# A change to a kernel

A Trainium2 kernel in raw Bass. Each change is traced through the code before it is run; then its result is given, and at the end why.

## The inputs

From the reference program:

~~~python
D_MODEL = 1024
BATCH = 1
SEQ = 256
DEPTH = 1
N_META = 16
BLK = 128
META_BLK = BLK
MLA_HEADS = 6
MLA_Q_RANK = 256
MLA_KV_RANK = 128
MLA_NOPE = 64
MLA_ROPE = 32
MLA_V = 64
ROPE_THETA = 10000.0
DIFF_HEADS = 4
DIFF_QK = 32
DIFF_V = 2 * DIFF_QK
SWA_HEADS = 6
SWA_KV_HEADS = 2
SWA_HD = 64
WINDOW = 128
REL_BUCKETS = 32
REL_MAX_DIST = 128
N_BIAS_HEADS = DIFF_HEADS + SWA_HEADS
D_FF = -(-(8 * D_MODEL) // (3 * 256)) * 256
NEG_INF = -1e30
IN_WIDTHS = (MLA_Q_RANK, MLA_KV_RANK, MLA_ROPE,
             DIFF_HEADS * 2 * DIFF_QK, DIFF_HEADS * 2 * DIFF_QK, DIFF_HEADS * DIFF_V,
             SWA_HEADS * SWA_HD, SWA_KV_HEADS * SWA_HD, SWA_KV_HEADS * SWA_HD)
D_IN = sum(IN_WIDTHS)
IN_OFFSETS = tuple(sum(IN_WIDTHS[:i + 1]) for i in range(len(IN_WIDTHS) - 1))
D_MIX = MLA_HEADS * MLA_V + DIFF_HEADS * DIFF_V + SWA_HEADS * SWA_HD
DN_HEADS = 8
DN_HEAD_DIM = 128
DN_W = DN_HEADS * DN_HEAD_DIM
DN_CONV = 4
DN_CHUNK = 64
NSA_HEADS = 16
NSA_GROUPS = 4
def setup_inputs(seed=0):
    out = dict(first_inputs(seed))
    for name, value in second_inputs(seed + 1).items():
        if name != "x":
            out[name + "_2"] = value
    return out
def setup_inputs(seed=0):
    import zlib
    import numpy as np
    out = dict(_drawn_inputs(seed))
    spreads = {}
    factors = {'attn_norm': 3.239,
     'mla_q_norm': 8.0,
     'mla_kv_norm': 8.0,
     'diff_lambda': 4.817,
     'diff_subln': 5.139,
     'swa_sinks': 22.869,
     'ffn_norm': 3.308,
     'norm_mix_2': 4.436,
     'dn_out_norm_2': 8.0,
     'nsa_q_norm_2': 8.0,
     'nsa_k_norm_cmp_2': 200.0,
     'nsa_k_norm_slc_2': 81.737,
     'nsa_k_norm_win_2': 92.607,
     'cmp_pos_k_2': 8.0,
     'cmp_pos_v_2': 29.24,
     'norm_mlp_2': 12.533}
    for name, (base, spread) in spreads.items():
        noise = np.random.default_rng([zlib.crc32(name.encode()), seed]).standard_normal(out[name].shape)
        drawn = base * np.exp(spread * noise) if base else spread * noise
        out[name] = __import__('jax').numpy.asarray(drawn.astype(out[name].dtype))
    for name, factor in factors.items():
        out[name] = (out[name] * factor).astype(out[name].dtype)
    return out
~~~

## The kernel

This version passes the check below. Parts that the changes do not touch are left out, as marked.

~~~python
import math
from contextlib import ExitStack
import numpy as np
import concourse.bass as bass
from concourse import mybir
F32 = mybir.dt.float32
I32 = mybir.dt.int32
F32R = mybir.dt.float32r
ALU = mybir.AluOpType
ACT = mybir.ActivationFunctionType
AXX = mybir.AxisListType.X
P = 128
D = 1024
KD = D // P
SEQ = 256
TT = SEQ // P
# ... lines 17 to 29 left out
NSH, NSG, ND = 16, 4, 64
# ... lines 31 to 87 left out
PIECES = list(WIDTHS)
WHOLE = {n for n in PIECES if n.split(".")[0] in ("mla", "cmp")}
BY_POOL = {n for n in PIECES if "." in n and n.split(".")[0] in ("dv1", "dq0", "dq1", "z0", "z1")}
INDEX = {n: i for i, n in enumerate(PIECES)}
# ... lines 92 to 100 left out
def build(nc, consts, params, weights, x, meta, out, line_dram):
    ctx = ExitStack()
    with ctx:
# ... lines 104 to 106 left out
        def sem(name):
            if name not in sems:
                sems[name] = ctx.enter_context(nc.semaphore(name))
            return sems[name]
# ... lines 111 to 115 left out
        X = sb("X", [P, TT, D])
        hT = sb("hT", [P, 2, KD, ALL], F32R)
        ones = sb("ones", [P, P])
        st = sb("st", [P, 192])
# ... lines 120 to 143 left out
        def both(start, tiles, width):
            assert start + 2 * tiles * width <= ARENA
            return arena_r[:, start:start + 2 * tiles * width].rearrange("p (s k n) -> p s k n", s=2, k=tiles)
        KM = 4 * ALL
        one = lay(0, [("Xm", D), ("Xn", TT * D), ("Xnm", D), ("cT", 3 * ALL), ("cnT", 3 * ALL), ("sqT", 3 * ALL),
# ... lines 149 to 151 left out
        end = sum(w for w in [D, TT * D, D, 12 * ALL, MH * SEQ, MH * ALL, 2 * SEQ, 2 * ALL, 3 * SEQ, ALL, 3 * 768,
                              DH * ALL, SH * 144, SH * ALL, 4 * ALL])
        att1 = lay(end, [("S", 2 * KM), ("PTm", 2 * 512), ("final", D), ("causal", ALL)])
        att1 |= lay(0, [("PT", 2 * 4 * SEQ), ("y", TT * D)])
        yT = both(4096, KD, SEQ)
        ffn1 = lay(0, [("Xn", TT * D), ("sg", 4 * SEQ), ("v", 4 * SEQ)])
        aT = both(8192, FT1, SEQ)
        two = lay(0, [("Xn", TT * D)])
        nsa = lay(0, [("PT", 2 * 4 * SEQ), ("Q", TT * D), ("qT", KD * SEQ), ("ksw", TT * 512), ("KT", 4 * SEQ),
                      ("VV", TT * 512), ("blk", 2 * 16 * 60), ("alibi", NSH * SEQ), ("cv", 3 * NH2 * SEQ),
                      ("Z", TT * D), ("O", TT * D)])
        nsa["S"] = nsa["Q"]
        nsa["PTm"] = nsa["ksw"]
        dn = lay(0, [("Kt", 2048), ("KnT", 2048), ("Vb", 2048), ("DT", 2048), ("QKD", 2048), ("LT", 2048), ("Xi", 2048),
                     ("level", LEVELS * P)])
        dn["M"] = nsa["cv"][:, 0:2048]
        dn["Yi"] = nsa["cv"][:, 2048:4096]
        dnp = nsa
# ... lines 170 to 173 left out
        junk3 = [arena[:, at:at + TT * D].rearrange("p (t n) -> p t n", t=TT) for at in (4096, end)]
# ... lines 175 to 180 left out
        def bank_of(name):
            return psum[:, jobs[name][0], :]
        job_piece = {}
        keep_ahead = {}
        def full(eng, name):
            if eng in keep_ahead:
                keep_ahead[eng](job_piece[name] + AHEAD)
            b, n = jobs[name]
            eng.wait_ge(bank_full[b], n + 1)
# ... lines 190 to 197 left out
        def signal(ins, name, by=1):
            ins.then_inc(sem(name), by)
            counts[name] = counts.get(name, 0) + by
            return counts[name]
        piece_used = {}
        def used_up(eng, name):
            after = piece_used[name]
# ... lines 205 to 209 left out
        def loaded(eng, name):
            i = INDEX[name]
# ... lines 212 to 220 left out
        def groups_one():
            got = []
            for qt in range(TT):
                keys = META + P * (qt + 1)
                for name, hs in [("mla", range(0, 4)), ("mla", range(4, 6)), ("dif", range(0, 2)), ("dif", range(2, 4)),
                                 ("swa", range(0, 4)), ("swa", range(4, 6))]:
                    got.append(dict(kind=name, qt=qt, hs=list(hs), keys=keys, meta=META, tiles=qt + 1,
                                    name=f"{name}{qt}_{hs[0]}"))
            return got
        def groups_two():
            got = []
            for qt in range(TT):
                for g in range(NSG):
                    hs = list(range(4 * g, 4 * g + 4))
                    got.append(dict(kind="cmp", qt=qt, hs=hs, keys=NC, meta=NC, tiles=0, name=f"cmp{qt}_{g}"))
                    for kind in ("slc", "win"):
                        got.append(dict(kind=kind, qt=qt, hs=hs, keys=P * (qt + 1), meta=0, tiles=qt + 1,
                                        name=f"{kind}{qt}_{g}"))
# ... lines 239 to 247 stand in the diff
                n_maps = 0
            g["maps"] = [(h, c) for h in g["hs"] for c in range(2)] if g["kind"] == "dif" else [(h, 0) for h in g["hs"]]
            g["first"] = n_maps
# ... lines 251 to 258 left out
        def heads_v(g, h):
# ... lines 260 to 266 left out
            V = nsa["VV"].rearrange("p (t n) -> p t n", t=TT)
            return [V[:, t, off:off + 64] for t in range(TT)], None
        def heads_qk(g, h, c):
# ... lines 270 to 282 left out
            q = nsa["qT"].rearrange("p (h n) -> p h n", h=KD)[r:r + 64, h % 8, qs]
# ... lines 284 to 286 left out
            return q, nsa["KT"].rearrange("p (h n) -> p h n", h=4)[r:r + 64, slot, ks]
        def map_bias(g, h):
# ... lines 289 to 296 left out
            return nsa["alibi"].rearrange("p (h n) -> p h n", h=NSH)[:, h, P * (1 - g["qt"]):2 * P]
        def slabs(g):
            own, width = (att1, ALL) if g["kind"] in ("mla", "dif", "swa") else (nsa, SEQ)
            par_ = g["i"] % 2
            S = own["S"].rearrange("p (b m n) -> p b m n", b=2, m=4)[:, par_]
            PT = own["PT"].rearrange("p (b m n) -> p b m n", b=2, m=4)[:, par_]
# ... lines 303 to 316 left out
        kcn = nsa["O"][0:16, 0:256]
# ... lines 318 to 323 left out
        def last_turn(g):
            per = 512 // (P * g["tiles"]) if g["tiles"] else 0
# ... lines 326 to 328 left out
        def _(pe):
            mm = nc.tensor.matmul
            taken = [1 - AHEAD]
            def opened(name, bank=None):
                if bank is None:
                    bank = turn[0] % turn[1]
                    turn[0] += 1
                if used[bank]:
                    pe.wait_ge(bank_free[bank], used[bank])
                jobs[name] = (bank, used[bank])
                used[bank] += 1
                return psum[:, bank, :]
            def closed(ins, name):
                ins.then_inc(bank_full[jobs[name][0]], 1)
                job_piece[name] = taken[0]
            def whole(name):
                taken[0] = INDEX[name.split(".")[0] + ".0"]
                return loaded(pe, name)
            def split(name):
                taken[0] = INDEX[name] + 1
                pe.wait_ge(sem("split_pool" if name in BY_POOL else "split_vector"), TURN[name])
                return split_slot(name)
            def done_with(name, last):
                piece_used[name] = ("piece_used", signal(last, "piece_used"))
            def three(ps, stationary, moving, start, stop):
                (a, b), (c, d) = stationary, moving
                mm(ps, a, c, start=start, stop=False)
                mm(ps, a, d, start=False, stop=False)
                return mm(ps, b, c, start=False, stop=stop)
# ... lines 358 to 361 left out
            def transposes_of(src, name_of, gain_tiles=KD, meta=None):
                for k in range(gain_tiles):
                    name = name_of(k)
                    ps = opened(name)
# ... lines 366 to 407 left out
            def turned(g):
# ... lines 409 to 415 left out
                if g["meta"]:
                    name = f"tm_{g['name']}"
                    ps = opened(name)
                    for n in range(nm):
                        last = nc.tensor.transpose(ps[0:g["meta"], P * n:P * n + P], E[:, probs_slot(g, n), 0:g["meta"]], ident)
                    closed(last, name)
                per = 512 // (P * g["tiles"]) if g["tiles"] else 0
                for n in range(nm if per else 0):
                    name = f"tt_{g['name']}_{n // per}"
                    if n % per == 0:
                        ps = opened(name)
                    for t in range(g["tiles"]):
                        at = P * ((n % per) * g["tiles"] + t)
                        last = nc.tensor.transpose(ps[:, at:at + P], E[:, probs_slot(g, n), g["meta"] + P * t:g["meta"] + P * t + P],
                                                   ident)
                    if n % per == per - 1 or n == nm - 1:
                        closed(last, name)
            def weighted(g):
# ... lines 434 to 438 left out
                if g["tiles"]:
                    per = 512 // (P * g["tiles"])
                    for j in range((nm + per - 1) // per):
                        freed(pe, f"tt_{g['name']}_{j}")
                ps = opened(name)
                for n, h in enumerate(g["hs"]):
                    vt, vm = heads_v(g, h)
                    o = ps[:, 64 * n:64 * n + 64]
                    if g["meta"]:
                        last = mm(o, PTm[0:g["meta"], P * n:P * n + P], vm, start=True, stop=g["tiles"] == 0)
                    for t in range(g["tiles"]):
                        at = P * (n * g["tiles"] + t)
                        flat = PT.rearrange("p m n -> p (m n)")
                        last = mm(o, flat[:, at:at + P], vt[t], start=(t == 0 and not g["meta"]),
                                  stop=(t == g["tiles"] - 1))
                closed(last, name)
# ... lines 455 to 470 left out
            for v in range(2):
                if v == 0:
                    pe.wait_ge(sem("relneg"), 1)
                ps = opened(f"line{v}")
                oh = cst("onehot").rearrange("p (v n) -> p v n", v=2)
                a = PARAM["rel"][0]
                closed(mm(ps[0:BH, 0:LINE], pbuf[0:33, a:a + BH], oh[0:33, v, :], start=True, stop=True), f"line{v}")
            def latent_sums():
                pe.wait_ge(sem("ones"), 1)
                ps = opened("lat_q")
# ... lines 481 to 483 left out
                closed(mm(ps[:, 0:ALL], ones[:, :], sq[:, 1, :], start=False, stop=True), "lat_q")
                ps = opened("lat_kv")
                closed(mm(ps[:, 0:ALL], ones[:, :], sq[:, 2, :], start=True, stop=True), "lat_kv")
            real = slice(META, ALL)
            every = slice(0, ALL)
            for what in FEATURES1:
                name = "p1_" + what
                ps = opened(name)
                cols = real if what[:2] in ("dq", "sq") else every
                w = ALL if cols is every else SEQ
                closed(feature_product("in1_" + what, cols, ps[:, 0:w]), name)
                piece_used["in1_" + what] = name
                if what == "dq1":
# ... lines 497 to 504 left out
            for h in range(MH):
                ps = opened(f"mq_{h}")
# ... lines 507 to 510 left out
                closed(last, f"mq_{h}")
                ps = opened(f"mk_{h}")
                closed(mm(ps[0:64, 0:ALL], wk[:, h, :], cn[:, 2, :], start=True, stop=True), f"mk_{h}")
            for t in range(-1, TT):
                name = f"mv_{t}"
                ps = opened(name)
                m, cols = (META, slice(0, META)) if t < 0 else (P, slice(META + P * t, META + P * t + P))
                closed(mm(ps[0:m, 0:384], cn[:, 2, cols], wv, start=True, stop=True), name)
            piece_used["mla.0"] = piece_used["mla.1"] = piece_used["mla.2"] = "mv_1"
# ... lines 520 to 529 left out
            tiles2 = [slice(P * t, P * t + P) for t in range(TT)]
            for nh in range(2):
                token_products(f"out1_{nh}", [(f"o1_{nh}_{t}", tiles2[t]) for t in range(TT)], yT)
            def norm_turn(tag, count, src):
                pe.wait_ge(sem(tag), count)
                pe.wait_ge(sem(tag + "_act"), 1)
                transposes_of(src, lambda k: f"{tag}_{k}")
            norm_turn("norm2", 1, ffn1["Xn"].rearrange("p (t n) -> p t n", t=TT))
# ... lines 538 to 559 stand in the diff
            def hidden2(f0, nf):
                pe.wait_ge(sem("hidden2"), (f0 + nf) // 2)
            for f in range(FT1):
                name = f"gu_{f}"
                ps = opened(name)
                done_with(f"gate.{f}", feature_product(f"gate.{f}", tok, ps[:, 0:SEQ]))
                closed(feature_product(f"up1.{f}", tok, ps[:, SEQ:2 * SEQ]), name)
                piece_used[f"up1.{f}"] = name
# ... lines 568 to 572 left out
            def two_tokens(uname, tag, acts=hT):
                token_products(uname, [(f"{tag}_{t}", tiles2[t]) for t in range(TT)], acts)
            w = [half.rearrange("p (k n) -> p k n", k=KD) for half in split("small.0")]
            for t in range(TT):
                ps = opened(f"small_{t}")
                for k in range(KD):
                    need(k)
                    last = three(ps[:, 0:64], [hT[:, s, k, tiles2[t]] for s in range(2)], [h[:, k, :] for h in w],
                                 k == 0, k == KD - 1)
                closed(last, f"small_{t}")
            piece_used["small.0"] = "small_1"
            def feature_pair(uname, n, name):
                ps = opened(name)
                for j in range(2):
                    piece = f"{uname}.{2 * n + j}"
                    last = feature_product(piece, tok, ps[:, SEQ * j:SEQ * j + SEQ])
                    if j == 0:
                        done_with(piece, last)
                closed(last, name)
                piece_used[piece] = name
# ... lines 593 to 600 left out
            two_tokens("ksw", "nk")
            u = [whole(f"cmp.{n}").rearrange("p (l n) -> p l n", n=P) for n in range(4)]
            blk = nsa["blk"].rearrange("p (s l n) -> p s l n", s=2, l=16)
            freed(pe, "kvc_0")
            freed(pe, "kvc_1")
            ps = opened("hid")
# ... lines 607 to 609 left out
            closed(last, "hid")
            for n in range(4):
                piece_used[f"cmp.{n}"] = "hid"
            two_tokens("vsw", "nv")
            freed(pe, "hid")
            ps = opened("kvc2")
# ... lines 616 to 620 left out
            closed(last, "kvc2")
            for n in range(2):
                conv_half("k", 0, 0, n)
            Q = nsa["Q"].rearrange("p (t n) -> p t n", t=TT)
            pe.wait_ge(sem("nq_norm"), 2)
            for k in range(KD):
                name = f"nqT_{k}"
                ps = opened(name)
                for t in range(TT):
                    last = nc.tensor.transpose(ps[:, P * t:P * t + P], Q[:, t, P * k:P * k + P], ident)
                closed(last, name)
            for n in range(2):
                conv_half("k", 0, 4, n)
            ps = opened("kcT")
            pe.wait_ge(sem("kc_norm"), 1)
            for s in range(2):
                last = nc.tensor.transpose(ps[:, 16 * s:16 * s + NC], kcn[0:NC, P * s:P * s + P], ident[0:NC, 0:NC])
            closed(last, "kcT")
            ksw = nsa["ksw"].rearrange("p (t n) -> p t n", t=TT)
            pe.wait_ge(sem("nk_norm"), 2)
            for b in range(2):
                name = f"nkT_{b}"
                ps = opened(name)
                for s in range(2):
                    for t in range(TT):
                        src = ksw[:, t, 256 * b + P * s:256 * b + P * s + P]
                        at = SEQ * s + P * t
                        last = nc.tensor.transpose(ps[:, at:at + P], src, ident)
                closed(last, name)
            for what in EARLY:
                conv_half(*what)
# ... lines 652 to 659 left out
            extra = {i: [lambda w=what: conv_half(*w)] for i, what in zip(FILL, FILLERS)}
            attention(G2, extra)
            cv = dnp["cv"].rearrange("p (w h n) -> p w h n", w=3, h=NH2)
            def cv_turn(w, tag):
                for t in range(TT):
                    for q in range(2):
                        name = f"{tag}_{t}_{q}"
                        ps = opened(name)
                        for n in range(GH):
                            last = nc.tensor.transpose(ps[:, P * n:P * n + P], cv[:, w, GH * q + n, P * t:P * t + P], ident)
                        closed(last, name)
# ... lines 671 to 676 left out
            ps = opened("gc")
            for t in range(TT):
                mm(ps[:, 8 * t:8 * t + 8], cst("upper"), gl[:, t, :], start=True, stop=True)
            closed(mm(ps[:, 16:24], ones[:, :], gl[:, 0, :], start=True, stop=True), "gc")
# ... lines 681 to 688 left out
            Kt = dn["Kt"].rearrange("p (t h n) -> p t h n", t=TT, h=NH2)
# ... lines 690 to 702 left out
            for t, q in pairs:
                for what in ("qk", "kk", "br"):
                    name = f"{what}_{t}_{q}"
                    ps = opened(name)
                    for n in range(GH):
                        h = GH * q + n
                        c = slice(P * t, P * t + P)
                        if what == "br":
                            last = mm(ps[:, P * n:P * n + P], be[:, t, h:h + 1].to_broadcast([P, P]), ident,
                                      start=True, stop=True)
                        else:
                            rhs = cv[:, 2, h, c] if what == "qk" else KnT[:, h, c]
                            last = mm(ps[:, P * n:P * n + P], KnT[:, h, c], rhs, start=True, stop=True)
                    closed(last, name)
            Xi = dn["Xi"].rearrange("p (g n) -> p g n", g=4)
            Yi = dn["Yi"].rearrange("p (g n) -> p g n", g=4)
            M = dn["M"].rearrange("p (g n) -> p g n", g=4)
            LTk = dn["DT"].rearrange("p (g n) -> p g n", g=4)
            for g in range(4):
                name = f"x0_{g}"
                ps = opened(name)
# ... lines 724 to 726 left out
                closed(last, name)
            for lv in range(1, LEVELS):
                for g in range(4):
                    name = f"m{lv}_{g}"
                    ps = opened(name)
# ... lines 732 to 739 left out
                    closed(last, name)
                for g in range(4):
                    freed(pe, f"m{lv}_{g}")
                    for what in (["dx", "dy"] if lv < LEVELS - 1 else ["dy"]):
                        name = f"{what}{lv}_{g}"
                        ps = opened(name)
                        if what == "dy" and lv > 1:
                            freed(pe, f"dy{lv - 1}_{g}")
                        if what == "dx" and lv > 1:
                            freed(pe, f"dy{lv - 1}_{g}")
                        for n in range(GH):
                            s = slice(P * n, P * n + P)
                            a, b = (Yi, M) if what == "dx" else (M, Yi)
                            last = mm(ps[:, s], a[:, g, s], b[:, g, s], start=True, stop=True)
                        closed(last, name)
# ... lines 755 to 759 left out
            def heads_job(name, q, lhs, rhs):
                ps = opened(name)
# ... lines 762 to 764 left out
                closed(last, name)
            for t in range(TT):
# ... lines 767 to 773 left out
                for q in range(2):
                    freed(pe, f"vn_{t}_{q}")
                    if t == 0:
                        pe.wait_ge(sem("vne"), q + 1)
                        heads_job(f"s1_{q}", q, lambda h: Kt[:, 0, h, :], lambda h: VN[:, 1, h, :])
# ... lines 779 to 784 left out
            Onsa = nsa["O"].rearrange("p (t n) -> p t n", t=TT)
# ... lines 786 to 800 left out
            for n in range(8):
                for j in (2 * n, 2 * n + 1):
                    name = f"up_{j}"
                    ps = opened(name)
                    done_with(f"up2.{2 * j}", feature_product(f"up2.{2 * j}", tok, ps[:, 0:SEQ]))
                    closed(feature_product(f"up2.{2 * j + 1}", tok, ps[:, SEQ:2 * SEQ]), name)
                    piece_used[f"up2.{2 * j + 1}"] = name
# ... lines 808 to 811 left out
        def _(sp):
            for t in range(TT):
                sp.dma_start(X[:, t, :], x[P * t:P * t + P, :]).then_inc(sem(f"x{t}_in"), 16)
            sp.dma_start(one["Xm"][0:META, :], meta).then_inc(sem("meta_in"), 16)
            for name in ("x0_in", "x1_in", "meta_in"):
                sp.wait_ge(sem(name), 16)
            for i, name in enumerate(PIECES):
                if i >= RAW:
                    before = PIECES[i - RAW]
                    if before in WHOLE:
                        used_up(sp, before)
                    else:
                        sp.wait_ge(sem("split_pool" if before in BY_POOL else "split_vector"), TURN[before])
                w = WIDTHS[name]
                src = weights[STARTS[name]:STARTS[name] + P * w].rearrange("(p n) -> p n", p=P)
                sp.dma_start(raw[:, i % RAW, 0:w], src).then_inc(sem(f"piece_in{i % RAW}"), 16)
# ... lines 828 to 835 stand in the diff
            act.dma_start(cbuf[:, :], consts[:, 0:NCHELD]).then_inc(sem("const_in"), 16)
            act.dma_start(att1["causal"], consts[:, NCHELD:NEARLY]).then_inc(sem("const_in"), 16)
            act.dma_start(att1["S"][:, 0:NLATE - NEARLY], consts[:, NEARLY:NLATE]).then_inc(sem("const_in"), 16)
            act.dma_start(pbuf[:, :], params[:, 0:NHELD]).then_inc(sem("const_in"), 16)
            act.dma_start(att1["final"], params[:, NHELD:NPARAM]).then_inc(sem("final_in"), 16)
            at = [0]
            def first_parts(n):
                for name in PIECES[at[0]:n]:
                    at[0] += 1
                    if name in WHOLE or name in BY_POOL:
                        continue
# ... lines 847 to 850 left out
            def square_sums(src, col, junk, rows=P):
                return A(junk, src, ACT.Square, accum_out=st[0:rows, col:col + 1])
# ... lines 853 to 864 left out
            def half_sums(tag, job, junk):
                for nh in range(2):
                    for t in range(TT):
                        freed(act, job(t, nh))
                        s_ = slice(512 * nh, 512 * nh + 512)
                        signal(square_sums(X[:, t, s_], 2 * nh + t, junk[:, t, s_]), tag)
            def second_tile(which, dst):
                act.wait_ge(sem("rms" + which), 1)
                signal(A(dst[:, 1, :], X[:, 1, :], ACT.Copy, scale=st[:, 5:6]), "norm" + which + "_act")
# ... lines 874 to 885 left out
            def probs_out(g):
# ... lines 887 to 895 left out
                if g["tiles"]:
                    per = 512 // (P * g["tiles"])
                    flat = PT.rearrange("p m n -> p (m n)")
                    for j in range((nm + per - 1) // per):
                        w = P * g["tiles"] * min(per, nm - per * j)
# ... lines 901 to 912 left out
            for t in range(TT):
                act.wait_ge(sem(f"x{t}_in"), 16)
                signal(square_sums(X[:, t, :], t, jn[:, t, :]), "sq1")
# ... lines 916 to 933 left out
            for c, what in enumerate(["cq0", "cq1", "ckv"]):
                name = "p1_" + what
                full(act, name)
                signal(A(sqT[:, c, :], bank_of(name)[:, 0:ALL], ACT.Square), "lat_sq")
# ... lines 938 to 977 left out
            half_sums("sq2", lambda t, nh: f"o1_{nh}_{t}", ffn1["Xn"].rearrange("p (t n) -> p t n", t=TT))
# ... lines 979 to 989 left out
            for t in range(TT):
                for nh in range(2):
                    freed(act, f"d1_{t}_{nh}")
                signal(square_sums(X[:, t, :], t, junk3[0][:, t, :]), "sq3")
# ... lines 994 to 1001 left out
            act.wait_ge(sem("small_in"), 1)
            signal(A(sig[:, :], sig[:, :], ACT.Exp, scale=-1.0), "small_exp")
            signal(A(soft[:, 16:32], soft[:, 16:32], ACT.Exp, scale=-1.0), "small_exp")
# ... lines 1005 to 1010 stand in the diff
            cv = dnp["cv"].rearrange("p (w h n) -> p w h n", w=3, h=NH2)
            def silu_conv(w, first, half):
                for n in range(2):
# ... lines 1014 to 1017 left out
            def z_out(n):
                Z = dnp["Z"].rearrange("p (t n) -> p t n", t=TT)
                for t in range(TT):
                    name = f"z{n}_{t}"
                    full(act, name)
                    release(A(Z[:, t, 512 * n:512 * n + 512], bank_of(name), ACT.Silu), name)
            for n in range(2):
# ... lines 1025 to 1033 stand in the diff
            release(A(hid[:, :, :], hid_in, ACT.Gelu_apprx_tanh), "hid")
            for t in range(TT):
                full(act, f"nv_{t}")
                release(A(VV[:, t, :], bank_of(f"nv_{t}"), ACT.Copy), f"nv_{t}")
            turned_out(lambda k: f"nqT_{k}", nsa["qT"].rearrange("p (k n) -> p k n", k=KD), SEQ, lambda k: par("nsa_q"),
# ... lines 1039 to 1042 left out
            KT = nsa["KT"].rearrange("p (h n) -> p h n", h=4)
# ... lines 1044 to 1048 left out
                silu_conv(0, 4 * (half // 2), half % 2)
            for what in EARLY:
                silu_conv(*what[1:])
            extra = {i + 1: [lambda w=what: silu_conv(*w[1:])] for i, what in zip(FILL, FILLERS)}
# ... lines 1053 to 1058 stand in the diff
                    name = f"qt2_{t}_{q}"
                    full(act, name)
                    sqb = dn["M"].rearrange("p (g n) -> p g n", g=4)[:, 2 * t + q, :]
                    release(A(sqb, bank_of(name), ACT.Square), name)
# ... lines 1063 to 1076 left out
            M = dn["M"].rearrange("p (g n) -> p g n", g=4)
# ... lines 1078 to 1100 left out
            sgs = nsa["cv"][:, 4096:6144].rearrange("p (t n) -> p t n", t=TT)
# ... lines 1102 to 1117 left out
            half_sums("sq4", lambda t, nh: f"o2_{nh}_{t}", dn["Vb"].rearrange("p (t n) -> p t n", t=TT))
            second_tile("4", dn["Vb"].rearrange("p (t n) -> p t n", t=TT))
            turned_out(lambda k: f"norm4_{k}", hT, SEQ, lambda k: par("norm_mlp")[:, k:k + 1])
            for j in range(FT2 // 2):
# ... lines 1122 to 1127 left out
                signal(A(a2[:, 0, 2 * j:2 * j + 2, :], relu2[:, j % 4, :], ACT.Square), "hidden2_first")
            first_parts(len(PIECES))
        @block.gpsimd
        def _(pool):
# ... lines 1132 to 1143 left out
            pool.wait_ge(sem("x2"), 2)
            al = nsa["alibi"].rearrange("p (h n) -> p h n", h=NSH)
# ... lines 1146 to 1165 left out
            LT = dn["LT"].rearrange("p (g n) -> p g n", g=4)
            LTk = dn["DT"].rearrange("p (g n) -> p g n", g=4)
            for lv in range(1, LEVELS):
                for g in range(4):
# ... lines 1170 to 1173 left out
                    nc.gpsimd.tensor_tensor(
                        LTk[:, g, :].rearrange("p (n i) -> p n i", n=GH), LT[:, g, :].rearrange("p (n i) -> p n i", n=GH),
# ... lines 1176 to 1184 left out
        def _(dve):
            V_ = nc.vector
            def link(ins):
                n = signal(ins, "vector_step")
                dve.wait_ge(sem("vector_step"), n)
# ... lines 1190 to 1192 left out
                dve.wait_ge(sem("vector_step"), counts["vector_step"])
            at = [0]
            def second_parts(n):
                for name in PIECES[at[0]:n]:
                    at[0] += 1
                    if name in WHOLE or name in BY_POOL:
                        continue
                    first, second = split_slot(name)
                    dve.wait_ge(sem("first_parts"), TURN[name])
                    whole_piece = loaded(dve, name)
                    signal(V_.tensor_tensor(second, whole_piece, first.bitcast(F32), ALU.subtract), "split_vector")
# ... lines 1204 to 1303 left out
            def difference(g):
# ... lines 1305 to 1311 left out
                for n in range(2):
                    a, b = map_slot(g, E, 2 * n), map_slot(g, E, 2 * n + 1)
                    link(V_.tensor_scalar(a, a, difsum[:, c0 + 2 * n:c0 + 2 * n + 1], None, ALU.mult))
                    ins = V_.scalar_tensor_tensor(out=a, in0=b, scalar=difsum[:, c0 + 2 * n + 1:c0 + 2 * n + 2], in1=a,
# ... lines 1316 to 1349 left out
            for c, (name, n) in enumerate((("lat_q", MQR), ("lat_kv", MKR))):
                full(dve, name)
                release(V_.tensor_scalar(rs[:, 1 + c, :], bank_of(name)[:, 0:ALL], 1.0 / n, EPS, ALU.mult, ALU.add), name)
# ... lines 1353 to 1368 left out
            link(V_.tensor_tensor(rot[64:96, 0, :], rot[64:96, 0, :], rot[64:96, 1, :], ALU.add))
            signal(V_.tensor_copy(kT[64:96, :, :], rot[64:96, 0, :].unsqueeze(1).to_broadcast([32, MH, ALL])), "krot")
            for h in range(MH):
# ... lines 1372 to 1376 left out
                release(V_.tensor_tensor(qT[64:96, h, :], rot[64:96, 2, 0:SEQ], rot[64:96, 3, 0:SEQ], ALU.add), f"mq_{h}")
                freed(dve, f"mq_{h}")
            dve.wait_ge(sem("bias_in"), 80)
            def sublayer_norm(t):
# ... lines 1381 to 1385 left out
                link(V_.tensor_reduce(st[:, 32:36], sq, AXX, ALU.add))
# ... lines 1387 to 1403 left out
            residual([(t, nh, f"o1_{nh}_{t}") for nh in range(2) for t in range(TT)])
# ... lines 1405 to 1419 left out
            for t in range(TT):
                residual([(t, nh, f"d1_{t}_{nh}") for nh in range(2)])
                signal(V_.tensor_tensor(Xn[:, t, :], X[:, t, :], att1["final"], ALU.mult), "gained")
            dve.wait_ge(sem("sq3"), 2)
            link(V_.tensor_scalar(st[:, 0:2], st[:, 0:2], 1.0 / D, EPS, ALU.mult, ALU.add))
            link(V_.tensor_scalar(st[:, 24:26], st[:, 0:2], EPS, None, ALU.mult))
            dve.wait_ge(sem("sq3"), 4)
            link(V_.scalar_tensor_tensor(out=st[:, 2:4], in0=st[:, 2:4], scalar=1.0 / D, in1=st[:, 24:26],
                                         op0=ALU.mult, op1=ALU.add))
# ... lines 1429 to 1431 left out
            for t in range(TT):
                signal(V_.scalar_tensor_tensor(out=X[:, t, :], in0=X[:, t, :], scalar=st[:, 4 + t:5 + t], in1=att1["final"],
                                               op0=ALU.mult, op1=ALU.mult), "x2")
            turned_rest(lambda k: f"norm3_{k}", hT, SEQ, lambda k: par("norm_mix")[:, k:k + 1])
            for t in range(TT):
# ... lines 1437 to 1440 left out
                release(V_.tensor_tensor(soft[:, 8 * t:8 * t + 8], ps[:, 8:16], par("dt"), ALU.add), f"small_{t}")
# ... lines 1442 to 1446 left out
            link(V_.tensor_scalar(sig[:, :], sig[:, :], 1.0, None, ALU.add))
            link(V_.reciprocal(sig[:, :], sig[:, :]))
            link(V_.scalar_tensor_tensor(out=soft[:, 0:16], in0=soft[:, 0:16], scalar=0.0, in1=soft[:, 16:32],
                                         op0=ALU.max, op1=ALU.add))
# ... lines 1451 to 1453 left out
            blk = nsa["blk"].rearrange("p (s l g n) -> p s l g n", s=2, l=16, g=NSG)
            for s_ in range(2):
                name = f"kvc_{s_}"
                full(dve, name)
                for g in range(NSG):
                    r = 64 * (g % 2)
                    src = bank_of(name)[r:r + 64, SEQ * (g // 2):SEQ * (g // 2) + SEQ]
                    for odd in range(2):
# ... lines 1462 to 1465 left out
                        ins = V_.tensor_tensor(blk[o:o + 64, s_, :, g, :], view, bc(pos, [64, 16, NC]), ALU.add)
                        if g == NSG - 1 and odd == 1:
                            release(ins, name)
                        else:
                            step(ins)
            Q = nsa["Q"].rearrange("p (t n) -> p t n", t=TT)
            junk = nsa["O"]
# ... lines 1473 to 1479 stand in the diff
            for t in range(TT):
                v = Q[:, t, :].rearrange("p (h d) -> p h d", d=ND)
                signal(V_.tensor_tensor(v, v, bc(st[:, 96 + 16 * t:112 + 16 * t], [P, NSH, ND]), ALU.mult), "nq_norm")
            full(dve, "kvc2")
# ... lines 1484 to 1486 left out
            link(V_.tensor_tensor(scr[0:NC, 0:256], kcn[0:NC, :], kcn[0:NC, :], ALU.mult))
            link(V_.tensor_reduce(st[0:NC, 64:68], scr[0:NC, 0:256].rearrange("p (h d) -> p h d", d=ND), AXX, ALU.add))
            inv_rms(st[0:NC, 68:72], st[0:NC, 64:68], ND, st[0:NC, 72:76], st[0:NC, 76:80])
            k4 = kcn[0:NC, :].rearrange("p (h d) -> p h d", d=ND)
# ... lines 1491 to 1498 stand in the diff
                signal(V_.tensor_tensor(v, v, bc(st[:, 80 + 8 * t:88 + 8 * t], [P, 8, ND]), ALU.mult), "nk_norm")
            cv = nsa["cv"].rearrange("p (w h n) -> p w h n", w=3, h=NH2)
            taps = par("conv").rearrange("p (h j) -> p h j", j=4)
            def convolve(which, w, first, n):
# ... lines 1503 to 1508 left out
                for back in (1, 2, 3):
                    for h, raw in both:
                        o = cv[:, w, h, back:SEQ]
                        ins = V_.scalar_tensor_tensor(out=o, in0=raw[:, 0:SEQ - back], scalar=taps[:, 8 * w + h, 3 - back:4 - back],
                                                      in1=o, op0=ALU.mult, op1=ALU.add)
# ... lines 1514 to 1522 left out
            for what in EARLY:
                convolve(*what)
            def finish_two(g):
# ... lines 1526 to 1536 left out
                o = nsa["O"].rearrange("p (t h d) -> p t h d", t=TT, h=NSH)[:, t, g["hs"][0]:g["hs"][0] + 4, :]
                ps = bank_of(name)[:, 0:256].rearrange("p (h d) -> p h d", h=4)
                f4 = bc(st[:, 24:28], [P, 4, ND])
# ... lines 1540 to 1542 left out
                else:
# ... lines 1544 to 1546 left out
                    link(V_.tensor_tensor(o, o, tmp, ALU.add))
            extra = dict(zip(FILL, FILLERS))
# ... lines 1549 to 1557 left out
            Kt = dn["Kt"].rearrange("p (t h n) -> p t h n", t=TT, h=NH2)
            Vb = dn["Vb"].rearrange("p (t h n) -> p t h n", t=TT, h=NH2)
            pairs = [(t, q) for t in range(TT) for q in range(2)]
            def four(ap, q):
                return ap[:, GH * q:GH * q + GH]
            def heads_of(bank):
# ... lines 1564 to 1573 stand in the diff
                v = four(Kt[:, t], q)
                signal(V_.tensor_tensor(v, v, bc(st[:, 80 + 8 * t + GH * q:84 + 8 * t + GH * q], [P, GH, P]), ALU.mult), "kn")
            for t, q in pairs:
                name = f"vt2_{t}_{q}"
# ... lines 1578 to 1582 left out
            link(V_.tensor_reduce(st[:, 64:80], dn["M"].rearrange("p (h d) -> p h d", d=P), AXX, ALU.add))
# ... lines 1584 to 1603 left out
            LT = dn["LT"].rearrange("p (g n) -> p g n", g=4)
# ... lines 1605 to 1609 left out
            for t, q in pairs:
# ... lines 1611 to 1617 left out
                release(V_.tensor_tensor(LT[:, g, :], bank_of(f"kk_{t}_{q}"), Yi[:, g, :], ALU.mult), f"kk_{t}_{q}")
                freed(dve, f"kk_{t}_{q}")
                link(V_.tensor_tensor(heads_of(Yi[:, g, :]), heads_of(LT[:, g, :]), lev0, ALU.mult))
                signal(V_.tensor_tensor(heads_of(Yi[:, g, :]), idb, heads_of(Yi[:, g, :]), ALU.subtract), "y_new")
            for lv in range(1, LEVELS):
                for g in range(4):
                    for what in (["dx", "dy"] if lv < LEVELS - 1 else ["dy"]):
                        name = f"{what}{lv}_{g}"
                        full(dve, name)
                        tgt = (Xi if what == "dx" else Yi)[:, g, :]
                        release(V_.tensor_tensor(tgt, tgt, bank_of(name), ALU.subtract), name)
            VN = cv[:, 0].rearrange("p h n -> p (h n)").rearrange("p (w h n) -> p w h n", w=2, h=NH2)
            L4 = dn["LT"].rearrange("p (w h n) -> p w h n", w=2, h=NH2)
# ... lines 1631 to 1648 left out
            for q in range(2):
# ... lines 1650 to 1652 left out
                                         ALU.mult), name)
                freed(dve, name)
                name = f"o_1_{q}"
                release(V_.tensor_tensor(four(O4[:, 1], q), heads_of(bank_of(name)), four(L4[:, 1], q), ALU.add), name)
# ... lines 1657 to 1662 stand in the diff
            link(V_.tensor_tensor(st[:, 64:80], st[:, 64:80], rq, ALU.mult))
            inv_rms(st[:, 80:96], st[:, 64:80], P, st[:, 128:144], st[:, 160:176])
            link(V_.tensor_tensor(st[:, 80:96], st[:, 80:96], rq, ALU.mult))
            for t in range(TT):
# ... lines 1667 to 1669 left out
                signal(V_.tensor_tensor(O4[:, t], O4[:, t], nsa["Z"].rearrange("p (t h n) -> p t h n", t=TT, h=NH2)[:, t],
                                        ALU.mult), "dn_out")
            turned_rest(lambda k: f"onT_{k}", onT, SEQ)
            sgs = nsa["cv"][:, 4096:6144].rearrange("p (t n) -> p t n", t=TT)
            sgd = dn["QKD"].rearrange("p (t n) -> p t n", t=TT)
            mix = dn["Vb"].rearrange("p (t n) -> p t n", t=TT)
            tmp = dn["LT"].rearrange("p (t n) -> p t n", t=TT)
# ... lines 1677 to 1686 left out
            for n in range(2):
                for t in range(TT):
# ... lines 1689 to 1694 left out
                    signal(V_.tensor_tensor(mix[:, t, s_], mix[:, t, s_], tmp[:, t, s_], ALU.add), "mix")
            turned_rest(lambda k: f"mixT_{k}", mixT, SEQ)
            residual([(t, nh, f"o2_{nh}_{t}") for nh in range(2) for t in range(TT)])
            norm_rows("norm4", dn["Vb"].rearrange("p (t n) -> p t n", t=TT), "sq4")
            turned_rest(lambda k: f"norm4_{k}", hT, SEQ, lambda k: par("norm_mlp")[:, k:k + 1])
            residual([(t, nh, f"d2_{t}_{nh}") for t in range(TT) for nh in range(2)])
def shape_constants():
# ... lines 1702 to 1725 left out
    nf = np.maximum(n, half).astype(np.float32)
    large = half + (np.log(nf / np.float32(half)) / np.float32(math.log(128 / half)) * np.float32(BUCKETS - half)).astype(np.int32)
# ... lines 1728 to 1766 left out
def laid_weights(a):
    flat = np.empty(TOTAL, np.float32)
    def put(name, value):
# ... lines 1770 to 1773 left out
        for n, part in zip(names, np.split(value, cuts[:-1], axis=1)):
# ... lines 1775 to 1781 left out
    cq, ckv, kr, dq, dk, dv, sq, sk, sv = np.split(w, np.cumsum([256, 128, 32, 256, 256, 256, 384, 128]), axis=1)
# ... lines 1783 to 1785 left out
    for n, what in enumerate(FEATURES1):
# ... lines 1787 to 1825 left out
def kernel(**inputs):
# ... lines 1827 to 1832 left out
    ins = {k: nc.dram_tensor(k, v.shape, F32, kind="ExternalInput").ap() for k, v in arrays.items()}
# ... lines 1834 to 1838 left out
~~~

## The check

Each version is built for the chip and then run in the instruction-level simulator with its race detector on. The run must end, and the outputs must be finite and agree with the reference within bounds. A version can fail by a data race, a semaphore race, a deadlock, NaN or inf, wrong values, a read of memory that it has not written, or a refusal by the build. The simulator fills memory that was never written with NaN and refuses most reads of bytes that still belong to an earlier tile.

## Change 1, to the kernel above

~~~diff
--- before.py
+++ after.py
@@ -239,9 +239,9 @@
             return got
         G1, G2 = groups_one(), groups_two()
         CONVOLVED = [(w, p, first, n) for w, p in (("v", 1), ("q", 2)) for first in (0, 4) for n in range(2)]
-        EARLY = CONVOLVED[:2]
-        FILLERS = CONVOLVED[2:]
-        FILL = [0, 1, 4, 7, 10, 13]
+        EARLY = CONVOLVED[:1]
+        FILLERS = CONVOLVED[1:]
+        FILL = [0, 1, 3, 4, 7, 10, 13]
         n_maps = 0
         for i, g in enumerate(G1 + G2):
             if i == len(G1):
@@ -538,22 +538,32 @@
             tok = slice(0, SEQ)
             def down(what, f0, nf, tag, tiles, acts, ready):
                 ready(f0, nf)
+                def halves(f, t):
+                    w = split(f"{what}.{f}")
+                    for nh in range(2):
+                        job = f"{tag}_{t}_{nh}"
+                        if f == 0:
+                            opened(job, 4 + 2 * t + nh)
+                        last = three(bank_of(job), [acts[:, s, f, tiles2[t]] for s in range(2)],
+                                     [h[:, 512 * nh:512 * nh + 512] for h in w], f == 0, f == tiles - 1)
+                        if f == tiles - 1:
+                            closed(last, job)
+                    return last
+                if f0 + nf == tiles:
+                    for t in range(TT):
+                        for f in range(f0, f0 + nf):
+                            last = halves(f, t)
+                            if t == 0:
+                                continue
+                            if f == tiles - 1:
+                                piece_used[f"{what}.{f}"] = f"{tag}_1_1"
+                            else:
+                                done_with(f"{what}.{f}", last)
+                    return
                 for f in range(f0, f0 + nf):
-                    name = f"{what}.{f}"
-                    w = split(name)
                     for t in range(TT):
-                        for nh in range(2):
-                            job = f"{tag}_{t}_{nh}"
-                            if f == 0:
-                                opened(job, 4 + 2 * t + nh)
-                            last = three(bank_of(job), [acts[:, s, f, tiles2[t]] for s in range(2)],
-                                         [h[:, 512 * nh:512 * nh + 512] for h in w], f == 0, f == tiles - 1)
-                            if f == tiles - 1:
-                                closed(last, job)
-                    if f == tiles - 1:
-                        piece_used[name] = f"{tag}_1_1"
-                    else:
-                        done_with(name, last)
+                        last = halves(f, t)
+                    done_with(f"{what}.{f}", last)
             turn[0], turn[1] = 0, 4
             def hidden1(f0, nf):
                 pe.wait_ge(sem("hidden1"), f0 + nf)
@@ -828,8 +838,8 @@
             for t in range(TT):
                 for nh in range(2):
                     freed(sp, f"d2_{t}_{nh}")
-            sp.dma_start(out.rearrange("(t p) n -> p t n", p=P), X[:, :, :]).then_inc(sem("stored"), 16)
-            sp.wait_ge(sem("stored"), 16)
+                sp.dma_start(out[P * t:P * t + P, :], X[:, t, :]).then_inc(sem("stored"), 16)
+            sp.wait_ge(sem("stored"), 16 * TT)
         @block.scalar
         def _(act):
             A = nc.scalar.activation
@@ -1005,6 +1015,7 @@
             signal(A(soft[:, 48:56], par("a_log"), ACT.Exp), "small_exp")
             act.wait_ge(sem("small_exp"), 3)
             signal(A(soft[:, 16:32], soft[:, 16:32], ACT.Ln, bias=1.0), "small_ln")
+            act.wait_ge(sem("x2"), 2)
             Q = nsa["Q"].rearrange("p (t n) -> p t n", t=TT)
             ksw = nsa["ksw"].rearrange("p (t n) -> p t n", t=TT)
             VV = nsa["VV"].rearrange("p (t n) -> p t n", t=TT)
@@ -1025,9 +1036,11 @@
                 for t in range(TT):
                     name = f"nq{n}_{t}"
                     full(act, name)
+                    signal(A(nsa["O"][:, D * t + 512 * n:D * t + 512 * n + 512], bank_of(name), ACT.Square), "q_squares")
                     release(A(Q[:, t, 512 * n:512 * n + 512], bank_of(name), ACT.Copy), name)
             for t in range(TT):
                 full(act, f"nk_{t}")
+                signal(A(nsa["Z"][:, 1024 + 512 * t:1536 + 512 * t], bank_of(f"nk_{t}"), ACT.Square), "k_squares")
                 release(A(ksw[:, t, :], bank_of(f"nk_{t}"), ACT.Copy), f"nk_{t}")
             full(act, "hid")
             hid_in = bank_of("hid")[:, 0:128].rearrange("p (s n) -> p s n", s=2)[:, :, 0:60]
@@ -1053,6 +1066,12 @@
             attention(G2, extra)
             full(act, "pv_" + G2[-1]["name"])
             act.dma_start(dn["level"], consts[:, NLATE:NCONST]).then_inc(sem("level_in"), 16)
+            for t in range(TT):
+                for q in range(2):
+                    name = f"kt_{t}_{q}"
+                    full(act, name)
+                    sqb = dn["LT"].rearrange("p (g n) -> p g n", g=4)[:, 2 * t + q, :]
+                    signal(A(sqb, bank_of(name), ACT.Square), "key_squares")
             z_out(0)
             for t in range(TT):
                 for q in range(2):
@@ -1473,7 +1492,7 @@
             for n in range(2):
                 for t in range(TT):
                     freed(dve, f"nq{n}_{t}")
-            link(V_.tensor_tensor(junk, nsa["Q"], nsa["Q"], ALU.mult))
+            dve.wait_ge(sem("q_squares"), 4)
             link(V_.tensor_reduce(st[:, 64:96], junk.rearrange("p (h d) -> p h d", d=ND), AXX, ALU.add))
             inv_rms(st[:, 96:128], st[:, 64:96], ND, st[:, 128:160], st[:, 160:192])
             link(V_.tensor_scalar(st[:, 96:128], st[:, 96:128], ND ** -0.5, None, ALU.mult))
@@ -1491,8 +1510,8 @@
             signal(V_.tensor_tensor(k4, k4, bc(st[0:NC, 68:72], [NC, NSG, ND]), ALU.mult), "kc_norm")
             for t in range(TT):
                 freed(dve, f"nk_{t}")
-            link(V_.tensor_tensor(junk[:, 1024:2048], nsa["ksw"], nsa["ksw"], ALU.mult))
-            link(V_.tensor_reduce(st[:, 64:80], junk[:, 1024:2048].rearrange("p (h d) -> p h d", d=ND), AXX, ALU.add))
+            dve.wait_ge(sem("k_squares"), 2)
+            link(V_.tensor_reduce(st[:, 64:80], nsa["Z"][:, 1024:2048].rearrange("p (h d) -> p h d", d=ND), AXX, ALU.add))
             inv_rms(st[:, 80:96], st[:, 64:80], ND, st[:, 128:144], st[:, 160:176])
             for t in range(TT):
                 v = nsa["ksw"][:, 512 * t:512 * t + 512].rearrange("p (h d) -> p h d", d=ND)
@@ -1564,10 +1583,10 @@
                 return bank.rearrange("p (h n) -> p h n", h=GH)
             for t, q in pairs:
                 full(dve, f"kt_{t}_{q}")
+                dve.wait_ge(sem("key_squares"), 2 * t + q + 1)
                 release(V_.tensor_copy(four(Kt[:, t], q), heads_of(bank_of(f"kt_{t}_{q}"))), f"kt_{t}_{q}")
             for t, q in pairs:
                 freed(dve, f"kt_{t}_{q}")
-            link(V_.tensor_tensor(dn["LT"], dn["Kt"], dn["Kt"], ALU.mult))
             link(V_.tensor_reduce(st[:, 64:80], dn["LT"].rearrange("p (h d) -> p h d", d=P), AXX, ALU.add))
             inv_rms(st[:, 80:96], st[:, 64:80], 1, st[:, 128:144], st[:, 160:176])
             for t, q in pairs:
@@ -1657,6 +1676,7 @@
             for q in range(2):
                 freed(dve, f"o_0_{q}")
                 freed(dve, f"o_1_{q}")
+            second_parts(INDEX["gn1.3"] + 1)
             link(V_.tensor_tensor(dn["LT"], dn["Xi"], dn["Xi"], ALU.mult))
             link(V_.tensor_reduce(st[:, 64:80], dn["LT"].rearrange("p (h d) -> p h d", d=P), AXX, ALU.add))
             link(V_.tensor_tensor(st[:, 64:80], st[:, 64:80], rq, ALU.mult))
~~~

### Trace

1. Hunks in order.
 - a: `EARLY` shrinks to one entry, `FILLERS` grows to seven, `FILL` to seven.
 - b: the last chunk of `down` runs t outside f (banks 4 to 7, split slots, `piece_used`).
 - c: the store becomes two DMAs on `stored`.
 - d: ACT waits `x2` >= 2.
 - e: ACT squares nq banks into `nsa["O"]` (`q_squares`) and nk banks into `nsa["Z"][:, 1024:2048]` (`k_squares`).
 - f: ACT squares kt banks into `dn["LT"]` (`key_squares`).
 - g: DVE drops three products and waits on those semaphores instead.
 - h: DVE gets an early `second_parts(INDEX["gn1.3"] + 1)`.

2. Hunk a. `CONVOLVED` has 2*2*2 = 8 entries; 1 + 7 = 8, and `FILL` has 7 keys, so no zip drops one. The concatenation keeps the same conv order. Both DVE and ACT run `for what in EARLY`, then extras: DVE at 0,1,3,4,7,10,13 and ACT at 1,2,4,5,8,11,14. G2 has 2*4*3 = 24 groups, so each key is reached. ACT meets each half one group after DVE, as the adjacent keys 0 and 1 already did.

3. Hunk b, sums. Middle chunk: each f runs t = 0 then 1, then `done_with`, as before. Last chunk: t=0 runs f0..tiles-1, then t=1 the same. `start` is true only at f == 0, `stop` only at f == tiles-1. Job (t, nh) owns bank 4+2t+nh, so every bank still sees f in ascending order and no group clears another's bits. `opened` comes at f == 0. Were the first chunk also the last, t=1 would still open its own banks.

4. Hunk b, slots. Is a piece released while t=1 still needs it? `if t == 0: continue` skips the release, so `piece_used` rises only after the t=1 matmul; the last piece goes by job `{tag}_1_1`. The repeated `split` waits on a semaphore level already reached. Does t=0 need more pieces at once than there are slots? It holds nf pieces together; the slot count and the nf of the calls are in lines left out. That stays open, without a printed line that shows a shortage.

5. Hunk b, look-ahead. `closed` for t=0 at f == tiles-1 records `taken` = INDEX+1, the same value as before. DVE at `full(d1_0_0)` therefore splits as far ahead as before. The t=1 matmuls use pieces already split for t=0, so PE does not need DVE for them. The last piece goes by job `d1_1_1` as it did earlier. No cycle closes here.

6. Hunk c. For each t, `freed(sp, ...)` on both nh precedes the DMA of `X[:, t, :]`; the two jobs free after the DVE residual writes. Rows 128t..128t+127 equal the old "(t p)" view. Two DMAs add 32 and the only wait is for 32, so a partial count cannot satisfy it. As the Trainium skill's DMA page says, only the full count means landed.

7. Hunk e, bytes. Offsets in nsa: PT 0, Q 2048, qT 4096, ksw 6144, KT 7168, VV 8192, blk 9216, alibi 11136, cv 15232, Z 21376, O 23424, ending at 25472. The value `end` sums to 19600, so att1 S is 19600 to 21776, PTm to 22800, final to 23824, causal to 24096. O overlaps final and causal; Z[1024:] is 22400 to 23424 and overlaps PTm and final. Could ACT overwrite `final` while DVE reads it? Its last printed reader is the pair signalling "x2", and the added `act.wait_ge(sem("x2"), 2)` closes it. DVE issues x2 before it releases the small jobs, so this wait cannot hang.

8. Hunk e, readers. ACT signals 2*2 = 4 q_squares; DVE waits for 4, then reduces. The layout D*t + 512n matches Q, so 32 sums of 64 columns are right. `kcn` shares O[0:16, 0:256], but DVE writes it after its own reduce, and all four ACT writes precede that reduce. The k squares go to Z, so they do not overwrite O[1024:2048] while DVE reduces it. Offsets 1024+512t match ksw, giving 16 sums. The later `z_out` write to Z comes after attention, which needs nk_norm and so that reduce. Other users of O or Z in lines 318 to 323 are not printed.

9. Hunk e, banks. Square and Copy are both on ACT, and `release` sits on the Copy. The PSUM page of the Trainium skill calls the ScalarE queue strict FIFO; the Copy follows the Square and both only read the bank. DVE does not touch those banks. The removed `link`s took no foreign waits with them; the `freed` waits for Q and ksw stay.

10. Hunk f, bytes. dn LT is 10240 to 12288, on top of blk (to 11136) and alibi (from 11136). Could ACT overwrite alibi early? ACT has passed `full(act, "pv_" + G2[-1]["name"])`; that product needs exponentials made from biased scores, so the alibi reads are over. blk was read by "hid", before attention. Whether `tmp` of `finish_two` lies in LT is in lines left out.

11. Hunk f, order. ACT signals counts 1..4 in (t, q) order; DVE waits 2t+q+1 = 1, 2, 3, 4 before each copy, so the two reads of one kt bank are apart. This matters, since read against read on one bank and quadrant is a collision. The release is on the DVE copy, after ACT's read. Slice 2t+q of 512 columns equals Kt's (t, h, n), so the 16 sums of 128 agree. Does ACT, now waiting for kt before `z_out(0)`, block PE? kt reads the w=0 part of `cv`, complete by then; the relative PE order of z0 is left out.

12. Hunk h. `second_parts` waits on `first_parts` for each piece up to gn1.3. A cycle would need ACT or PE to wait, before those pieces, for DVE's later dn_out. DVE's waits on o_0 and o_1 are already met. ACT's and PE's code between (1078 to 1100, 786 to 800) is left out, so the printed lines show no such cycle. `at[0]` makes later calls continue without repeats, and pieces already split are skipped.

13. Weighing. No printed line gives a certain fault. Among the open places are the slot depth for hunk b and the ACT and PE order for hunk h, both of which would end in a deadlock. The riskiest new access is the ACT Square into O and Z over `att1["final"]`, closed by the x2 wait; next is the shared kt bank, closed by the key_squares wait. The forecast is that the version will pass.

Verdict before the run: it passes the check (chance of passing: 72 in 100).

### Result

The version failed with a data race.

~~~text
RaceCondition: Single-core race (core 0)
WRITE(st) without proper synchronization with prior op READ(st) which is DVE instruction #525, but this WRITE is only synchronized with DVE instructions through #524.
Prior Instruction I-10524 : DVE TensorTensor wait:S[vector_step]>=175 out=[dt.float32@arena_set+23424:[[25472, 15], [1, 256]]] in=[dt.float32@arena_set+23424:[[25472, 15], [1, 256]], dt.float32@st_set+68:[[192, 15], [1, 4], [0, 64]]] op=AluOpType.mult  update:S[kc_norm]++1
Current Instruction I-10528 : DVE TensorReduce wait:S[k_squares]>=2 out=[dt.float32@st_set+64:[[192, 128], [1, 16]]] in=[dt.float32@arena_set+22400:[[25472, 128], [64, 16], [1, 64]]] op=AluOpType.add axis=AxisListType.X  update:S[vector_step]++1
~~~

## Trying a fix

The message says that the TensorReduce I-10528, which writes `st[:, 64:80]`, is ordered with DVE only through #524, while #525 reads `st`. That reader is the multiply for "kc_norm", I-10524: it takes `st[0:NC, 68:72]`, columns inside 64 to 80 on the first 15 partitions. Its wait for `vector_step` 175 orders it after `inv_rms`, and it increments only "kc_norm". Before change 1, the squaring of `nsa["ksw"]` stood between, and its `link` waited for a later DVE completion. Hunk g replaced it with a wait for ACT's `k_squares`, which counts no DVE work. A repair needs a DVE wait for "kc_norm" >= 1 before the reduce. The other two replaced products need none: `freed` on the kt banks waits for DVE's own copies, and the q reduce precedes this message.

~~~diff
--- before.py
+++ after.py
@@ -1512,4 +1512,5 @@
                 freed(dve, f"nk_{t}")
             dve.wait_ge(sem("k_squares"), 2)
+            dve.wait_ge(sem("kc_norm"), 1)
             link(V_.tensor_reduce(st[:, 64:80], nsa["Z"][:, 1024:2048].rearrange("p (h d) -> p h d", d=ND), AXX, ALU.add))
             inv_rms(st[:, 80:96], st[:, 64:80], ND, st[:, 128:144], st[:, 160:176])
~~~

"kc_norm" is incremented once, by the very multiply that reads `st[0:NC, 68:72]`, so a wait for 1 orders the reduce after that read. The multiply is issued earlier on the same engine, and nothing it needs lies behind the wait, so no deadlock arises. The first fault may have hidden others: ACT's early squares in `dn["LT"]` against a temporary of `finish_two` in a left-out line, or the earlier `second_parts`. These keep the odds short of certain. Chance of passing: 77 in 100.

The patched version passed the check.

The run confirms that the wait for "kc_norm" clears the reported race and that no other fault stops this version; the patched version was not run on a chip. The patch cures the fault. It gives up only the chance for DVE to start the k reduction before its own k4 product completes, and all of change 1 stays. The printed code shows no second place to mend. Hunks f and h passed together with the rest, and neither was tested alone.

## Why change 1 failed

The deciding rule comes from the message: a DVE write is ordered after an earlier DVE read only if a wait or an explicit drain covers that reader's completion. Before the change, the `link` on the `junk[:, 1024:2048]` product gave this, since its `vector_step` wait also covered the earlier DVE instruction.

For a chip the case is unclear: the Trainium skill's VectorE page measures an unsafe same-engine read-after-write, while this pair is a write after a read.

The trace in hindsight. Step 9 fell short: "The removed `link`s took no foreign waits with them" holds for waits on other engines, but it looked only for those and for PSUM banks. It assumed without a check that a `link` protects nothing beyond its own product and the reduction that follows. The definition `dve.wait_ge(sem("vector_step"), n)` makes every `link` a point where DVE has waited for its own latest work.

Listing DVE's neighbours at that place, with the `st` columns that each one reads or writes, would have shown the overlap. The waits between them are all met by ACT.

Steps 7 and 8 checked the arena ranges of O and Z, but neither checked the `st` columns. Step 13's "No printed line gives a certain fault" was false: the `kc_norm` signal, the waits after it and the reduction are all printed. It weighed two possible deadlocks and the arena and bank accesses, but not `st`. The patched version ended its run, so the deadlocks feared there for hunks b and h did not occur.

To carry over. When a DVE product that waited for itself is moved to another engine, list what the preceding unwaited DVE instructions read and write, scratch columns of `st` included, and check that the next DVE write to them still follows a wait or an explicit drain that covers those instructions.
